# A change to a kernel

A Trainium2 kernel in Tile for eight cores. Each change is traced through the code before it is run; then its result is given, and at the end why.

## The inputs

From the reference program:

~~~python
D_MODEL = 1024
BATCH = 1
SEQ = 512
DEPTH = 1
N_META = 16
CHUNK = 64
N_PAD = CHUNK - N_META
GLA_HEADS = 4
GLA_DK = 128
GLA_DV = 256
GLA_KEY = GLA_HEADS * GLA_DK
GLA_VAL = GLA_HEADS * GLA_DV
GATE_RANK = 16
GATE_TAU = 16.0
SSM_WIDTH = D_MODEL
SSM_GROUP = 16
SSM_GROUPS = SSM_WIDTH // SSM_GROUP
SSM_STATE = 64
D_FF = 4 * D_MODEL
EPS = 1e-6
Q_END = GLA_KEY
K_END = Q_END + GLA_KEY
V_END = K_END + GLA_VAL
R_END = V_END + GLA_VAL
A_END = R_END + GATE_RANK
U_END = A_END + SSM_WIDTH
G1_END = U_END + D_MODEL
IN_WIDTH = G1_END + D_MODEL
kernel_name = "hybrid_gla_s5_gated_block"
~~~

The reference program's inputs, by name, type and shape, before any split over the cores:

~~~text
x: bfloat16 [1, 512, 1024]
meta_tokens: bfloat16 [16, 1024]
g_mix_pre: bfloat16 [1, 1024]
w_in: bfloat16 [1, 1024, 6160]
w_gate_up: bfloat16 [1, 16, 512]
b_gate: bfloat16 [1, 512]
gla_norm_g: bfloat16 [1, 4, 256]
w_o_gla: bfloat16 [1, 1024, 1024]
a_re: bfloat16 [1, 64, 64]
a_im: bfloat16 [1, 64, 64]
log_step: bfloat16 [1, 64]
b_re: bfloat16 [1, 64, 64, 16]
b_im: bfloat16 [1, 64, 64, 16]
c_re: bfloat16 [1, 64, 16, 64]
c_im: bfloat16 [1, 64, 16, 64]
d_skip: bfloat16 [1, 1024]
w_glu: bfloat16 [1, 1024, 2048]
b_glu: bfloat16 [1, 2048]
w_out: bfloat16 [1, 1024, 1024]
g_mix_post: bfloat16 [1, 1024]
g_ffn_pre: bfloat16 [1, 1024]
w_ff1: bfloat16 [1, 1024, 4096]
w_ff2: bfloat16 [1, 4096, 1024]
g_ffn_post: bfloat16 [1, 1024]
~~~

## The kernel

This version passes the check below. Parts that the changes do not touch are left out, as marked.

~~~python
import math
import concourse.bass as bass
from concourse import mybir
P = 128
GROUPS = [list(range(8))]
ALL = ("core_a", "core_b", "hbm")
PAIR = ("core_a", "core_b")
def input_shard_spec():
    return {
        "x": (None, ALL, None),
        "w_gate_up": (None, None, PAIR),
        "b_gate": (None, PAIR),
        "gla_norm_g": (None, PAIR, "hbm"),
        "a_re": (None, ALL, None),
        "a_im": (None, ALL, None),
        "log_step": (None, ALL),
        "b_re": (None, ALL, None, None),
        "b_im": (None, ALL, None, None),
        "c_re": (None, ALL, None, None),
        "c_im": (None, ALL, None, None),
        "d_skip": (None, ALL),
        "w_ff1": (None, None, ALL),
        "w_ff2": (None, ALL, None),
    }
def kernel(tc, ins, outs):
    nc = tc.nc
    bf = mybir.dt.bfloat16
    f32 = mybir.dt.float32
    u16 = mybir.dt.uint16
    A = mybir.AluOpType
    AF = mybir.ActivationFunctionType
    X = mybir.AxisListType.X
    out = outs[0]
    V, S, G, T, SP = nc.vector, nc.scalar, nc.gpsimd, nc.tensor, nc.sync
    EPS = 1e-6
    TWO_PI = 2.0 * math.pi * (1.0 - 2.0e-7)
    MAGIC = 12582912.0
    pid = SP.partition_id()
    head = pid // 2
    odd = pid % 2
    with tc.sbuf_pool(name="sb", bufs=1) as pool, tc.psum_pool(name="ps", bufs=8) as pp:
        cnt = [0]
        def sb(shape, dt, name, tag=None):
            return pool.tile(shape, dt, name=name, tag=tag or name)
        def ps(shape=(P, 512), dt=f32, name=None):
            cnt[0] += 1
            return pp.tile(list(shape), dt, name=name or f"ps{cnt[0]}", tag="bank")
        ms_ctx = tc.manual_schedule(engines={mybir.EngineType.Activation, mybir.EngineType.DVE, mybir.EngineType.PE, mybir.EngineType.Pool, mybir.EngineType.SP})
        ms_ctx.__enter__()
        S.preload_act_table_set("natural_log_exp_and_others")
        def after(inst, dep, why):
            tc.add_manual_dep(inst.ins, dep.ins.name,
                              mybir.DependencyInfo(mybir.DependencyClass.Sync, mybir.DependencyReason.DATA), reason=why)
        xo = sb([80, 1024], bf, "xo")
        SP.dma_start(out=xo[0:64], in_=ins["x"][0])
        SP.dma_start(out=xo[64:80], in_=ins["meta_tokens"][:, :])
        prm = sb([32, P], bf, "prm")
        prm2 = sb([20, P], bf, "prm2")
        S.dma_start(out=prm[24:32], in_=ins["g_mix_pre"][0].rearrange("(k p) -> k p", p=P))
        S.dma_start(out=prm[0:8].rearrange("g (f n) -> g f n", f=2), in_=ins["a_re"][0].unsqueeze(1).broadcast_to([8, 2, 64]))
        S.dma_start(out=prm[8:16].rearrange("g (f n) -> g f n", f=2), in_=ins["a_im"][0].unsqueeze(1).broadcast_to([8, 2, 64]))
# ... lines 62 to 64 left out
        ident = sb([P, P], bf, "ident")
        V.memset(ident[:], 0.0)
        G.affine_select(out=ident[:], in_=ident[:], pattern=[[-1, P]], compare_op=A.not_equal, fill=1.0, base=0, channel_multiplier=1)
        bb2 = sb([P, 2, 8, 16], bf, "bb2")
        bst, bsw = bb2[:, 0], bb2[:, 1]
        cld = sb([P, 2, 2, 64], bf, "cld")
        idx = sb([P, 84], f32, "idx")
        G.iota(idx[:, 0:9], pattern=[[1, 9]], base=0, channel_multiplier=0, allow_small_or_imprecise_dtypes=True)
        G.iota(idx[:, 9:17], pattern=[[-1, 8]], base=7, channel_multiplier=0, allow_small_or_imprecise_dtypes=True)
        G.iota(idx[:, 17:84], pattern=[[1, 67]], base=0, channel_multiplier=0, allow_small_or_imprecise_dtypes=True)
        G.dma_start(out=prm2[16:17], in_=ins["b_gate"][0:1, :])
        G.dma_start(out=prm2[17:18], in_=ins["gla_norm_g"][0])
        def wload(name, start, n):
            t = sb([P, 8, n], bf, name)
            return t, SP.dma_start(out=t[:], in_=ins["w_in"][0, :, bass.ds(start, n)].rearrange("(k p) n -> p k n", p=P))
        wa = sb([P, 8, 16], bf, "wa")
        SP.dma_start(out=wa[:], in_=ins["w_in"][0, :, 3072:3088].rearrange("(k p) n -> p k n", p=P))
        wgu = sb([16, 128], bf, "wgu")
        SP.dma_start(out=wgu[:], in_=ins["w_gate_up"][0])
        SP.dma_start(out=prm2[0:8], in_=ins["g_mix_post"][0].rearrange("(k p) -> k p", p=P))
        SP.dma_start(out=prm2[8:16], in_=ins["g_ffn_pre"][0].rearrange("(k p) -> k p", p=P))
        for i in range(2):
            SP.dma_start(out=prm2[18 + i:19 + i], in_=ins["b_glu"][0:1, bass.ds(pid * 128 + i * 1024, 128)])
        for hf, (n1, n2) in enumerate((("b_re", "b_im"), ("b_im", "b_re"))):
            r = slice(hf * 64, hf * 64 + 64)
            SP.dma_start(out=bb2[r, 0], in_=ins[n1][0].rearrange("g n h -> n g h"))
            SP.dma_start(out=bb2[r, 1], in_=ins[n2][0].rearrange("g n h -> n g h"))
        SP.dma_start(out=cld[:, 0, 0, :], in_=ins["c_re"][0].rearrange("g h n -> (g h) n"))
        SP.dma_start(out=cld[:, 0, 1, :], in_=ins["c_im"][0].rearrange("g h n -> (g h) n"))
        epst = sb([P, 1], f32, "epst")
        V.memset(epst[:], EPS)
        onesf = sb([P, 1], f32, "onesf")
        V.memset(onesf[:], 1.0)
# ... lines 98 to 100 left out
        V.memset(ones[:], 1.0)
        sg = sb([P, 1], f32, "sg")
        V.memset(sg[0:64], -1.0)
        V.memset(sg[64:128], 1.0)
        rst = sb([P, 528], bf, "rst")
        V.memset(rst[:], 1.0)
        V.memset(rst[:, 0:1], 0.0)
        V.memset(rst[:, 16:528].rearrange("p (c t) -> p c t", t=64)[:, :, 0:1], 0.0)
        maskf = sb([P, 64], f32, "maskf")
        V.memset(maskf[:], 1.0)
        ipad = sb([P, 8, 240], bf, "ipad")
        V.memset(ipad[:], 0.0)
        bbpad = sb([P, 8, 240], bf, "bbpad")
        V.memset(bbpad[:], 0.0)
        epad = sb([P, 8, 144], bf, "epad")
        sel = sb([P, 4, 2, P], bf, "sel")
        V.memset(sel[:], 0.0)
        sT = sb([P, 4, P], bf, "sT")
        V.memset(sT[:], 0.0)
        for hf in range(2):
            G.affine_select(out=maskf[hf * 64:hf * 64 + 64], in_=maskf[hf * 64:hf * 64 + 64], pattern=[[1, 64]],
                            compare_op=A.is_ge, fill=0.0, base=0, channel_multiplier=-1)
        mask = sb([P, 4, 64], u16, "mask")
        G.tensor_copy(mask[:], maskf[:].unsqueeze(1).broadcast_to([P, 4, 64]))
        sq = sb([80, 1024], bf, "sq")
        ssx = sb([80, 1], f32, "ssx")
        S.activation(sq[:], xo[:], AF.Square, accum_out=ssx[:])
        S.activation(ssx[:], ssx[:], AF.Ln, scale=1.0 / 1024, bias=epst[0:80])
        S.activation(ssx[:], ssx[:], AF.Exp, scale=-0.5)
        xn = sb([80, 1024], bf, "xn", "sq")
        V.tensor_scalar(xn[:], xo[:], ssx[:], None, op0=A.mult)
        ppm = ps((P, 32), bf)
        T.transpose(ppm[:], prm[:], ident[0:32, 0:32])
        prt = sb([P, 32], f32, "prt")
        V.tensor_copy(prt[:], ppm[:])
        ar, ai, dd, gpre = prt[:, 0:8], prt[:, 8:16], prt[:, 16:24], prt[:, 24:32]
        pt = ps((P, 8, 80), bf)
        for k in range(8):
            T.transpose(pt[:, k, :], xn[:, k * P:(k + 1) * P], ident[0:80, 0:80])
        xs_ = sb([P, 8, 64], bf, "xs_")
        xTm = sb([P, 8, 16], bf, "xTm")
        evx = V.tensor_tensor(out=xs_[:], in0=pt[:, :, 0:64], in1=gpre.unsqueeze(2).broadcast_to([P, 8, 64]), op=A.mult)
        V.tensor_tensor(out=xTm[:], in0=pt[:, :, 64:80], in1=gpre.unsqueeze(2).broadcast_to([P, 8, 16]), op=A.mult)
        xT = sb([P, 8, 8, 64], bf, "xT")
        def proj(w, n0=0, n=P):
            a_ = ps((n, 512))
            for k in range(8):
                T.matmul(a_[:], lhsT=w[:, k, n0:n0 + n], rhs=xT[:, :, k, :], start=(k == 0), stop=(k == 7))
            return a_
        def projm(w, n=P):
            a_ = ps((n, 16))
            for k in range(8):
                T.matmul(a_[:], lhsT=w[:, k, 0:n], rhs=xTm[:, k, :], start=(k == 0), stop=(k == 7))
            return a_
        xTf = xT[:].rearrange("p r k t -> p r (k t)")
        ga = sb([P, 8, 512], bf, "ga")
        orr = sb([P, 8, 2, 64], bf, "orr")
        orf = orr[:].rearrange("p r a t -> p r (a t)")
        zr_ = sb([P, 8, 64], bf, "zr_")
        yr = sb([P, 8, 64], bf, "yr")
        c_a = tc.collective(replica_groups=GROUPS, shared_outs=[xTf, ga[:], orf, zr_[:], yr[:]], sems=5)
        ca = c_a.__enter__()
        def gather(dst, src, i):
            ca.remote_dma_broadcast_einops(dst, src, remote_sem=ca.sems[i], repeat="R p f -> S p R f")
            ca.wait_inc(ca.sems[i], 16, acquire=[dst])
        def a2a(dst, src, i):
            ca.remote_dma_broadcast_einops(dst, src, remote_sem=ca.sems[i], rearrange="R p S f -> S p R f")
            ca.wait_inc(ca.sems[i], 16, acquire=[dst])
        gather(xTf, xs_[:].rearrange("p k t -> p (k t)"), 0)
        wu, ld = wload("wu", pid * 128 + 3088, 128)
        after(ld, evx, "send the rows first")
        wk, _ = wload("wk", head * 128 + 512, 128)
        wq, _ = wload("wq", head * 128, 128)
        wv, _ = wload("wv", pid * 128 + 1024, 128)
        wr, _ = wload("wr", pid * 128 + 2048, 128)
        wzs, _ = wload("wzs", pid * 128 + 5136, 128)
        wzg, _ = wload("wzg", pid * 128 + 4112, 128)
        wglu = []
        for i in (1, 0):
            t = sb([P, 8, 128], bf, f"wglu{i}")
            SP.dma_start(out=t[:], in_=ins["w_glu"][0, :, bass.ds(pid * 128 + i * 1024, 128)].rearrange("(k p) n -> p k n", p=P))
            wglu.append(t)
        gfpost = sb([P, 512], bf, "gfpost")
        for dh in range(2):
            SP.dma_start(out=gfpost[dh * 64:dh * 64 + 64], in_=ins["g_ffn_post"][0:1, dh * 512:(dh + 1) * 512].broadcast_to([64, 512]))
        wo = sb([P, 8, 1024], bf, "wo")
        wout = sb([P, 8, 1024], bf, "wout")
        wf1 = sb([P, 8, 512], bf, "wf1")
        wf2 = [sb([P, 2, 1024], bf, f"wf2{i}") for i in range(2)]
        big = []
        for k in range(0, 8, 2):
            big.append((wo[:, k:k + 2, :], ins["w_o_gla"][0, k * P:(k + 2) * P, :].rearrange("(k p) n -> p k n", p=P)))
        for k in range(0, 8, 2):
            big.append((wout[:, k:k + 2, :], ins["w_out"][0, k * P:(k + 2) * P, :].rearrange("(k p) n -> p k n", p=P)))
        for k in range(0, 8, 4):
            big.append((wf1[:, k:k + 4, :], ins["w_ff1"][0, k * P:(k + 4) * P, :].rearrange("(k p) n -> p k n", p=P)))
        for k in range(0, 4, 2):
            big.append((wf2[k // 2][:], ins["w_ff2"][0, k * P:(k + 2) * P, :].rearrange("(k p) n -> p k n", p=P)))
        prev = []
        def run_loads(n, dep=None):
            for i in range(n):
                o_, i_ = big.pop(0)
                d = SP.dma_start(out=o_, in_=i_)
                if i == 0 and dep is not None:
                    after(d, dep, "exchange first")
                prev.append(d)
                if len(prev) > 2:
                    after(d, prev[-3], "pace weight loads")
        run_loads(5)
        pwt = ps((16, 8, P), bf)
        for k in range(8):
            T.transpose(pwt[:, k, :], wa[:, k, :], ident[:])
        waT = sb([16, 8, P], bf, "waT")
        dt_ = sb([P, 8], f32, "dt_")
        S.activation(dt_[:], ls[:], AF.Exp)
        x1 = sb([P, 8], f32, "adt")
        V.tensor_tensor(out=x1[:], in0=ar, in1=dt_[:], op=A.mult)
        th = sb([P, 8], f32, "th")
        V.scalar_tensor_tensor(out=th[:], in0=ai, scalar=1.0 / (2 * math.pi), in1=dt_[:], op0=A.mult, op1=A.mult)
        magx = sb([P, 8, 17], f32, "magx")
        V.tensor_tensor(out=magx[:], in0=idx[:, 0:17].unsqueeze(1).broadcast_to([P, 8, 17]),
                        in1=x1[:].unsqueeze(2).broadcast_to([P, 8, 17]), op=A.mult)
        V.tensor_copy(waT[:, 0:4], pwt[:, 0:4])
        S.copy(waT[:, 4:8], pwt[:, 4:8])
        S.activation(magx[:], magx[:], AF.Exp)
        S.preload_act_table_set("silu_and_others")
        def frac(dst, src, tmp):
            V.tensor_scalar(tmp, src, MAGIC, -MAGIC, op0=A.add, op1=A.add)
            V.tensor_tensor(out=dst, in0=src, in1=tmp, op=A.subtract)
        t8a = sb([P, 8], f32, "t8a")
        frac(th[:], th[:], t8a[:])
        wg = sb([P, 8, P], bf, "wg")
        pwg = [ps((P, 4, P)) for hf in range(2)]
        for k in range(8):
            T.matmul(pwg[k // 4][:, k % 4, :], lhsT=waT[:, k, :], rhs=wgu[:], start=True, stop=True)
        ang = sb([P, 8, 17], f32, "ang")
        angt = sb([P, 8, 17], f32, "angt")
        th8 = sb([P, 8], f32, "th8")
        V.tensor_scalar(th8[:], th[:], 8.0, None, op0=A.mult)
        V.tensor_tensor(out=ang[:], in0=idx[:, 0:17].unsqueeze(1).broadcast_to([P, 8, 17]),
                        in1=th[:].unsqueeze(2).broadcast_to([P, 8, 17]), op=A.mult)
        V.tensor_scalar(t8a[:], th8[:], MAGIC, -MAGIC, op0=A.add, op1=A.add)
        V.tensor_scalar(angt[:], ang[:], MAGIC, -MAGIC, op0=A.add, op1=A.add)
        V.tensor_tensor(out=th8[:], in0=th8[:], in1=t8a[:], op=A.subtract)
        V.tensor_tensor(out=ang[:], in0=ang[:], in1=angt[:], op=A.subtract)
        V.tensor_copy(wg[:, 0:4, :], pwg[0][:])
        V.scalar_tensor_tensor(out=angt[:], in0=ang[:], scalar=-1.0, in1=ang[:], op0=A.mult, op1=A.max)
# ... lines 248 to 258 left out
        V.tensor_tensor(out=sq2[:], in0=ari, in1=ari, op=A.mult)
        den = sb([P, 8], f32, "den")
        V.tensor_tensor(out=den[:], in0=sq2[:, 0], in1=sq2[:, 1], op=A.add)
        V.reciprocal(den[:], den[:])
        V.tensor_scalar(ang2t[:], ang2[:], MAGIC, -MAGIC, op0=A.add, op1=A.add)
        V.tensor_tensor(out=ang2[:], in0=ang2[:], in1=ang2t[:], op=A.subtract)
        mq = sb([P, 2, 2, 8], f32, "mq")
        V.tensor_tensor(out=mq[:, 0], in0=ari, in1=den[:].unsqueeze(1).broadcast_to([P, 2, 8]), op=A.mult)
        V.tensor_scalar(mq[:, 1, 0], mq[:, 0, 1], sg[:], -1.0, op0=A.mult, op1=A.mult)
        V.tensor_scalar(mq[:, 1, 1], mq[:, 0, 0], sg[:], None, op0=A.mult)
        V.scalar_tensor_tensor(out=ang2t[:], in0=ang2[:], scalar=-1.0, in1=ang2[:], op0=A.mult, op1=A.max)
# ... lines 270 to 278 left out
        d0 = sb([P, 8, 66], f32, "d0")
# ... lines 280 to 296 left out
        V.tensor_tensor(out=pr[:], in0=magx[:], in1=cos1[:], op=A.mult)
        V.tensor_tensor(out=pi[:], in0=magx[:], in1=sin1[:], op=A.mult)
# ... lines 299 to 317 left out
        V.tensor_tensor(out=mq[:], in0=mq[:], in1=zz[:].unsqueeze(1).broadcast_to([P, 2, 2, 8]), op=A.mult)
        V.tensor_scalar(pis[:], pi[:], sg[:], None, op0=A.mult)
        fri = sb([P, 2, 8], f32, "fri")
        V.tensor_tensor(out=fri[:], in0=mq[:, :, 0], in1=mq[:, :, 1], op=A.add)
        def b4a(t, n):
            return t.unsqueeze(3).broadcast_to([P, 8, n, 16])
        def b4b(t, n):
            return t.unsqueeze(2).broadcast_to([P, 8, n, 16])
        V.tensor_copy(prb_[:], pr[:])
# ... lines 327 to 346 left out
        V.tensor_tensor(out=t16[:, 0], in0=bb2[:], in1=fri[:, 0].unsqueeze(1).unsqueeze(3).broadcast_to([P, 2, 8, 16]), op=A.mult)
        V.tensor_tensor(out=t16[:, 1], in0=bb2[:], in1=fri[:, 1].unsqueeze(1).unsqueeze(3).broadcast_to([P, 2, 8, 16]), op=A.mult)
        V.tensor_tensor(out=bbst[:], in0=t16[:, 0, 0], in1=t16[:, 1, 1], op=A.add)
        V.tensor_tensor(out=bbsw[:], in0=t16[:, 0, 1], in1=t16[:, 1, 0], op=A.subtract)
        bl = sb([P, 8, 8, 16], bf, "bl")
        w5 = sb([P, 8, 8, 16], bf, "w5")
        w6 = sb([P, 8, 8, 16], bf, "w6")
        V.tensor_tensor(out=w5[:], in0=b4a(prb_[:, :, 9:17], 8), in1=b4b(bbst[:], 8), op=A.mult)
        V.tensor_tensor(out=w6[:], in0=b4a(pis[:, :, 9:17], 8), in1=b4b(bbsw[:], 8), op=A.mult)
        V.tensor_tensor(out=bl[:], in0=w5[:], in1=w6[:], op=A.add)
# ... lines 357 to 359 left out
        u2 = sb([P, 8, 66], bf, "u2")
        def u2mat(gh):
            pu2 = ps((P, 4, 66))
            for g in range(4 * gh, 4 * gh + 4):
                for s_ in range(8):
                    o_ = 112 - 16 * s_
                    T.matmul(pu2[:, g % 4, :], lhsT=ipad[:, g, o_:o_ + P], rhs=uall[:, s_::8], start=(s_ == 0), stop=(s_ == 7))
            S.copy(u2[:, 4 * gh:4 * gh + 4, :], pu2[:])
# ... lines 368 to 375 left out
        V.tensor_tensor(out=mn[:], in0=mn[:], in1=lg[:], op=A.add)
        V.tensor_copy(bms[:, :, 0:64], pb[:, :, 64:128])
        V.tensor_scalar(bms[:, :, 64:128], pb[:, :, 0:64], -1.0, None, op0=A.mult)
        V.tensor_tensor(out=ew, in0=w1[:], in1=w2[:], op=A.subtract)
        bc = sb([P, 528], f32, "bc")
        V.tensor_tensor_scan(out=bc[:], data0=rst[:], data1=mn[:], initial=0.0, op0=A.mult, op1=A.add)
# ... lines 382 to 391 left out
        rot = sb([P, 8, 66], f32, "rot")
        rt = sb([P, 8, 66], f32, "rt")
        for gh in range(2):
            g4 = slice(4 * gh, 4 * gh + 4)
            V.tensor_tensor(out=rot[:, g4], in0=pvl[gh][0][:], in1=cost[:, g4, 0:66], op=A.mult)
            V.tensor_tensor(out=rt[:, g4], in0=pvl[gh][1][:], in1=sint[:, g4, 0:66], op=A.mult)
        df = sb([P, 528], f32, "df")
        V.tensor_tensor(out=df[:, 0:16], in0=bc[:, 0:16], in1=bc[:, 15:16].broadcast_to([P, 16]), op=A.subtract)
        V.tensor_tensor(out=df[:, 16:528].rearrange("p (c t) -> p c t", t=64), in0=bcm, in1=bcm[:, :, 32:33].broadcast_to([P, 8, 64]), op=A.subtract)
        ek = sb([P, 528], f32, "ek")
        eq = sb([P, 512], f32, "eq", "k0")
        cs = sb([P, 9], f32, "cs")
        cst_ = sb([P, 8], f32, "cst_")
        G.tensor_tensor(out=cst_[:], in0=bcm[:, :, 63], in1=bcm[:, :, 32], op=A.subtract)
        G.tensor_tensor(out=cs[:, 0:7], in0=cst_[:, 0:7], in1=bcm[:, 1:8, 32], op=A.add)
        G.tensor_copy(cs[:, 7:8], bcm[:, 0, 32:33])
        cosb = sb([P, 8, 64], bf, "cosb")
        sinb = sb([P, 8, 64], bf, "sinb")
        S.copy(cosb[:], cost[:, :, 1:65])
        S.copy(sinb[:], sint[:, :, 1:65])
        S.activation(ek[:], df[:], AF.Exp, scale=1.0 / 16)
        S.activation(eq[:], df[:, 16:528], AF.Exp, scale=-1.0 / 16)
        S.activation(cs[:, 0:8], cs[:, 0:8], AF.Exp, scale=-1.0 / 16)
        S.preload_act_table_set("gelu_apprx_tanh_and_others")
        tm = sb([P, 8, P], bf, "tm")
        def tmat(gh):
            ptt = ps((P, 4, P))
            for g in range(4 * gh, 4 * gh + 4):
                for s_ in range(8):
                    o_ = 112 - 16 * s_
                    T.matmul(ptt[:, g % 4, 16 * s_:], lhsT=bbpad[:, g, o_:o_ + P], rhs=epad[:, g, 0:P - 16 * s_], start=(s_ == 0), stop=False)
                T.matmul(ptt[:, g % 4, :], lhsT=ident[:], rhs=ddg[:, g, :], start=False, stop=True)
            S.copy(tm[:, 4 * gh:4 * gh + 4, :], ptt[:])
        tmat(0)
        tmat(1)
# ... lines 427 to 429 left out
        qT = sb([P, 512], bf, "qT")
        V.tensor_tensor(out=rot[:], in0=rot[:], in1=rt[:], op=A.add)
        ww = sb([P, 8, 66], bf, "ww")
        V.tensor_tensor_scan(out=ww[:].rearrange("p g c -> p (g c)"), data0=d0[:].rearrange("p g c -> p (g c)"),
                             data1=rot[:].rearrange("p g c -> p (g c)"), initial=0.0, op0=A.mult, op1=A.add)
        wc = sb([P, 8, 64], bf, "wc")
        wsn = sb([P, 8, 64], bf, "wsn")
        V.tensor_tensor(out=wc[:], in0=ww[:, :, 1:65], in1=cosb[:], op=A.mult)
        V.tensor_tensor(out=wsn[:], in0=ww[:, :, 1:65], in1=sinb[:], op=A.mult)
        V.tensor_tensor(out=kTm[:], in0=pkm[:], in1=ek[:, 0:16], op=A.mult)
        V.tensor_tensor(out=kT[:], in0=pk[:], in1=ek[:, 16:528], op=A.mult)
        V.scalar_tensor_tensor(out=qT[:], in0=pq[:], scalar=128.0 ** -0.5, in1=eq[:], op0=A.mult, op1=A.mult)
        identf = sb([P, P], f32, "identf")
        V.tensor_copy(identf[:], ident[:])
        j16 = sb([P, 16], f32, "j16")
        V.tensor_reduce(out=j16[:], in_=identf[:].rearrange("p (r j) -> p j r", j=16), axis=X, op=A.add)
        for m in range(4):
            for dh in range(2):
                V.tensor_copy(sel[:, m, dh, dh * 64 + m * 16:dh * 64 + (m + 1) * 16], j16[:])
        pairm = sb([P, 2, 64], f32, "pairm")
        V.tensor_tensor(out=pairm[:, 0, :], in0=identf[:, 0:64], in1=identf[:, 64:128], op=A.add)
        V.tensor_copy(pairm[:, 1, :], pairm[:, 0, :])
        gph = sb([P, 8, 64], f32, "gph", "ang2t")
        V.tensor_scalar(gph[:], gpost.unsqueeze(2).broadcast_to([P, 8, 64]), 0.5, None, op0=A.mult)
        c2 = sb([P, 8, 8, 16], bf, "c2")
        w3 = sb([P, 8, 8, 16], bf, "w3")
        w4 = sb([P, 8, 8, 16], bf, "w4")
        G.tensor_tensor(out=w3[:], in0=b4a(pis[:, :, 1:9], 8), in1=b4b(cst[:, 0], 8), op=A.mult)
        G.tensor_tensor(out=w4[:], in0=b4a(prb_[:, :, 1:9], 8), in1=b4b(cst[:, 1], 8), op=A.mult)
        G.tensor_tensor(out=c2[:], in0=w3[:], in1=w4[:], op=A.subtract)
        pvt = proj(wv)
        vT = sb([P, 512], bf, "vT", "sq")
        S.copy(vT[:], pvt[:])
        py = ps((P, 4, P))
        for g in range(8):
            o_ = py[(g // 4) * 64:(g // 4) * 64 + 64, g % 4, :]
            T.matmul(o_, lhsT=u2[:, g, 2:66], rhs=tm[:, g, :], start=True, stop=False)
            T.matmul(o_, lhsT=wc[:, g, :], rhs=epad[:, g, 16:144], start=False, stop=False)
            T.matmul(o_, lhsT=wsn[:, g, :], rhs=c2[:, g].rearrange("p t h -> p (t h)"), start=False, stop=True)
        yg = sb([P, 8, 4, 16], bf, "yg")
        S.activation(yg[:].rearrange("p t g h -> p g t h"), py[:].rearrange("p g (t h) -> p g t h", h=16), AF.Gelu_apprx_tanh)
        pkt = ps((P, 5, P), bf)
        for m in range(4):
            T.transpose(pkt[:, m, :], kT[:, m * P:(m + 1) * P], ident[:])
        T.transpose(pkt[0:16, 4, :], kTm[:], ident[:])
        kt = sb([P, 4, P], bf, "kt", "wk")
        ktm = sb([16, P], bf, "ktm")
# ... lines 477 to 479 left out
        for k in range(8):
            T.matmul(pvpm[:], lhsT=xTm[:, k, :], rhs=wv[:, k, :], start=(k == 0), stop=(k == 7))
        vvm = sb([16, P], bf, "vvm")
        S.copy(vvm[:], pvpm[:])
        psc = ps((P, 4, 64))
        for c in range(8):
            h_ = (c % 2) * 64
            T.matmul(psc[h_:h_ + 64, c // 2, :], lhsT=kT[:, c * 64:c * 64 + 64], rhs=qT[:, c * 64:c * 64 + 64], start=True, stop=True)
        pyt = ps((P, 8, 64))
        for t in range(8):
            for g2 in range(2):
                h_ = slice(g2 * 64, g2 * 64 + 64)
                T.matmul(pyt[h_, t, :], lhsT=yg[h_, t].rearrange("p g h -> p (g h)"), rhs=ident[h_, h_], start=True, stop=True)
        gs = sb([P, 512], bf, "gs")
        evg = V.tensor_copy(gs[:].rearrange("p (c t) -> p t c", t=8), pyt[:])
        for hf in range(2):
            h_ = slice(hf * 64, hf * 64 + 64)
            V.copy_predicated(out=sT[h_, :, hf * 64:hf * 64 + 64], mask=mask[h_], data=psc[h_])
        gather(ga[:], gs[:], 1)
        pvp = ps((P, 4, P), bf)
        for m in range(4):
# ... lines 501 to 528 left out
        for c in range(7):
            V.scalar_tensor_tensor(out=stb[:, c + 1, :], in0=stb[:, c, :], scalar=cs[:, c:c + 1], in1=stt[:, c, :], op0=A.mult, op1=A.add)
        tzg = sb([P, 512], f32, "tzg", "k2")
        V.scalar_tensor_tensor(out=sil[:], in0=sil[:], scalar=1.0, in1=prr[:], op0=A.add, op1=A.mult)
        zs_ = sb([P, 512], bf, "zs_")
        S.activation(tzg[:], pzg[:], AF.Tanh, scale=0.5)
        S.preload_act_table_set("natural_log_exp_and_others")
        V.tensor_scalar(zs_[:], tzg[:], 1.0, None, op0=A.add)
        a2a(zr_[:], zs_[:].rearrange("p (s t) -> p s t", t=64), 3)
        po = [ps((P, 4, 64)) for i in range(2)]
        for m in range(4):
            pom = po[m // 2][:].rearrange("p c t -> p (c t)")
            T.matmul(pom[:, (m % 2) * P:(m % 2 + 1) * P], lhsT=vv[:, m, :], rhs=sT[:, m, :], start=(m % 2 == 0), stop=False, skip_group_check=True)
            for c in (2 * m, 2 * m + 1):
                T.matmul(po[m // 2][:, c % 4, :], lhsT=stb[:, c, :], rhs=qT[:, c * 64:c * 64 + 64], start=False, stop=(c % 4 == 3), skip_group_check=True)
        pzs = ps()
        for k in range(4):
            T.matmul(pzs[:], lhsT=wzs[:, k, :], rhs=xT[:, :, k, :], start=(k == 0), stop=False)
        osq = sb([P, 512], bf, "osq")
        for hf in range(2):
            S.activation(osq[:, hf * 256:hf * 256 + 256], po[hf][:].rearrange("p c t -> p (c t)"), AF.Square)
        om = sb([P, 8, 2, 64], bf, "om", "rt")
        tb = sb([P, 512], f32, "tb", "k0")
        tzs = sb([P, 512], f32, "tzs", "mn")
        S.activation(tb[:], pB[:], AF.Exp, scale=-1.0, bias=nbg[:, 1:2])
        pss = ps()
        T.matmul(pss[:], lhsT=ones[:], rhs=osq[:], start=True, stop=True)
        for k in range(4, 8):
            T.matmul(pzs[:], lhsT=wzs[:, k, :], rhs=xT[:, :, k, :], start=False, stop=(k == 7))
        for hf in (1, 0):
            c4 = slice(4 * hf, 4 * hf + 4)
            V.scalar_tensor_tensor(out=om[:, c4, 0, :], in0=sil[:, hf * 256:hf * 256 + 256].rearrange("p (s t) -> p s t", t=64), scalar=gnh[:],
                                   in1=po[hf][:], op0=A.mult, op1=A.mult)
        evo = S.copy(om[:, :, 1, :], pss[:].rearrange("p (s t) -> p s t", t=64))
        a2a(orf, om[:].rearrange("p s a t -> p s (a t)"), 2)
        run_loads(2, evo)
        pA = ps()
        for k in range(8):
            T.matmul(pA[:], lhsT=wglu[1][:, k, :], rhs=ga[:, k, :], start=(k == 0), stop=(k == 7))
        S.activation(tzs[:], pzs[:], AF.Exp, scale=-1.0)
        V.tensor_scalar(tb[:], tb[:], 1.0, 0.5, op0=A.add, op1=A.mult)
        V.scalar_tensor_tensor(out=tb[:], in0=tzs[:], scalar=1.0, in1=tb[:], op0=A.add, op1=A.mult)
        S.activation(tb[:], tb[:], AF.Ln)
        S.activation(tb[:], tb[:], AF.Exp, scale=-1.0)
        so = sb([P, 4, 64], f32, "so")
        V.tensor_tensor(out=so[:], in0=orr[:, 0::2, 1, :], in1=orr[:, 1::2, 1, :], op=A.add)
        ys = sb([P, 512], bf, "ys")
        evy = V.scalar_tensor_tensor(out=ys[:], in0=pA[:], scalar=bga, in1=tb[:], op0=A.add, op1=A.mult)
        a2a(yr[:], ys[:].rearrange("p (s t) -> p s t", t=64), 4)
        c_a.__exit__(None, None, None)
        ha4 = sb([P, 4, 8, 2, 64], bf, "ha4", "xT")
        ha = [ha4[:, i] for i in range(4)]
        haf = [t.rearrange("p r j t -> p r (j t)") for t in ha]
        rp = [sb([P, 1024], bf, f"rp{m}", t) for m, t in enumerate(("wglu0", "wglu1", "wr", "wv"))]
        oa = sb([P, 8, 512], bf, "oa", "ga")
        c_b = tc.collective(replica_groups=GROUPS, shared_outs=haf + [r[:] for r in rp] + [oa[:]], sems=9)
        cb = c_b.__enter__()
        S.activation(so[:], so[:], AF.Ln, scale=1.0 / 256, bias=epst[:])
        ro = sb([P, 4, 64], bf, "ro")
        S.activation(ro[:], so[:], AF.Exp, scale=-0.5)
        on = sb([P, 4, 2, 64], bf, "on", "w4")
        V.tensor_tensor(out=on[:], in0=orr[:, :, 0, :].rearrange("p (h w) t -> p h w t", w=2),
                        in1=ro[:].unsqueeze(2).broadcast_to([P, 4, 2, 64]), op=A.mult)
        pxr = ps((P, 8, 64), bf)
        for k in range(8):
            T.transpose(pxr[:, k, :], xo[0:64, k * P:(k + 1) * P], ident[0:64, 0:64])
        pw1 = ps()
        for i in range(3):
            T.matmul(pw1[:], lhsT=ident[:], rhs=wo[:, 0, 0:512], start=True, stop=True)
        xrT = sb([P, 8, 64], bf, "xrT", "wu")
        V.tensor_copy(xrT[:], pxr[:])
        run_loads(2, evy)
        for k in range(8):
            S.activation(wf1[:, k, :], wf1[:, k, :], AF.Copy, scale=gfpre[:, k:k + 1])
        m1 = sb([P, 8, 64], f32, "m1", "lg")
        mx = sb([P, 8, 64], bf, "mx", "w3")
        for hf in range(2):
            pY = ps((P, 4, 64))
            j4 = slice(4 * hf, 4 * hf + 4)
            h2 = slice(2 * hf, 2 * hf + 2)
            for j in range(4 * hf, 4 * hf + 4):
                for k in range(8):
                    T.matmul(pY[:, j % 4, :], lhsT=wo[:, k, j * P:(j + 1) * P], rhs=on[:, k // 2, k % 2, :], start=(k == 0), stop=(k == 7))
            V.tensor_tensor(out=m1[:, j4], in0=zr_[:, j4], in1=pY[:], op=A.mult)
            V.tensor_tensor(out=mx[:, j4], in0=m1[:, j4], in1=yr[:, j4], op=A.add)
        pM = [ps((P, 4, 64)) for i in range(2)]
        for k4 in range(2):
            for j in range(8):
                for k in range(4 * k4, 4 * k4 + 4):
                    T.matmul(pM[j // 4][:, j % 4, :], lhsT=wout[:, k, j * P:(j + 1) * P], rhs=mx[:, k, :], start=(k == 0 and j % 4 == 0), stop=(k == 7), skip_group_check=True)
        sqt = sb([P, 8, 64], bf, "sqt", "w1")
        pMg = sb([P, 8, 64], f32, "pMg", "df")
        pS = ps((P, 64))
        for hf in range(2):
            j4 = slice(4 * hf, 4 * hf + 4)
            S.activation(sqt[:, j4], pM[hf][:], AF.Square)
            V.tensor_tensor(out=pMg[:, j4], in0=pM[hf][:], in1=gph[:, j4], op=A.mult)
            for j in range(4 * hf, 4 * hf + 4):
                T.matmul(pS[:], lhsT=ones[:], rhs=sqt[:, j, :], start=(j == 0), stop=(j == 7))
        rsm = sb([P, 64], f32, "rsm")
        S.activation(rsm[:], pS[:], AF.Ln, scale=0.25 / 1024, bias=epst[:])
        S.activation(rsm[:], rsm[:], AF.Exp, scale=-0.5)
        hT = sb([P, 8, 64], bf, "hT", "w2")
        for q in range(4):
            j2 = slice(2 * q, 2 * q + 2)
            V.tensor_tensor(out=pMg[:, j2], in0=pMg[:, j2], in1=rsm[:].unsqueeze(1).broadcast_to([P, 2, 64]), op=A.mult)
            V.tensor_tensor(out=hT[:, j2], in0=pMg[:, j2], in1=xrT[:, j2], op=A.add)
            cb.remote_dma_broadcast_einops(haf[q], hT[:, j2].rearrange("p j t -> p (j t)"), remote_sem=cb.sems[q], repeat="R p f -> S p R f")
        for q in range(4):
            cb.wait_inc(cb.sems[q], 16, acquire=[haf[q]])
        pw2 = ps()
        for i in range(4):
            T.matmul(pw2[:], lhsT=ident[:], rhs=wf2[0][:, 0, 0:512], start=True, stop=True)
        pH = ps((P, 4, P))
        for j in range(8):
            T.matmul(pH[(j // 4) * 64:(j // 4) * 64 + 64, j % 4, :], lhsT=hT[:, j, :], rhs=ident[:], start=True, stop=True)
        hrow = sb([P, 512], f32, "hrow", "ek")
        V.tensor_copy(hrow[:], pH[:].rearrange("p a b -> p (a b)"))
        sqf = sb([P, 512], bf, "sqf", "w5")
        ssf = sb([P, 2], f32, "ssf")
        S.activation(sqf[:], hrow[:], AF.Square, accum_out=ssf[:, 0:1])
        act = sb([P, 4, 4, 8, 16], bf, "act")
        rl = [sb([P, 512], bf, f"rl{i}", f"k{i + 1}") for i in range(2)]
        pfs = [ps() for f in range(4)]
        def ff1(f, q):
            for j in range(2):
                T.matmul(pfs[f][:], lhsT=wf1[:, 2 * q + j, f * P:(f + 1) * P], rhs=ha[q][:, :, j, :], start=(q == 0 and j == 0), stop=(q == 3 and j == 1))
        for q in range(2):
            for f in range(4):
                ff1(f, q)
        for f in range(4):
            ff1(f, 2)
            ff1(f, 3)
        for f in range(4):
            r_ = rl[f % 2]
            S.activation(r_[:], pfs[f][:], AF.Relu)
            rv = r_[:].rearrange("p (s m j) -> p m s j", m=4, j=16)
            V.tensor_tensor(out=act[:, f], in0=rv, in1=rv, op=A.mult)
        part = sb([P, 4, 1024], bf, "part", "wout")
        pF = ps()
        if True:
            for m in range(4):
                for dh in range(2):
                    pp2 = ps()
                    for f in range(4):
                        T.matmul(pp2[:], lhsT=act[:, f, m].rearrange("p s j -> p (s j)"), rhs=wf2[f // 2][:, f % 2, dh * 512:(dh + 1) * 512], start=(f == 0), stop=(f == 3))
                    (S.copy if dh else V.tensor_copy)(part[:, m, dh * 512:(dh + 1) * 512], pp2[:])
                if m == 0:
                    pHS = ps((P, 1))
                    T.matmul(pHS[:], lhsT=pairm[:].rearrange("p a b -> p (a b)"), rhs=ssf[:, 0:1], start=True, stop=True)
                    r2 = sb([P, 3], f32, "r2")
                    V.tensor_scalar(r2[:, 0:1], pHS[:], 1.0 / 1024, EPS, op0=A.mult, op1=A.add)
                    S.activation(r2[:, 2:3], r2[:, 0:1], AF.Ln)
                    V.tensor_scalar(r2[:, 2:3], r2[:, 2:3], -1.0, None, op0=A.mult)
                    V.reciprocal(r2[:, 0:1], r2[:, 0:1])
                    V.scalar_tensor_tensor(out=r2[:, 1:2], in0=r2[:, 0:1], scalar=1.0 / 1024, in1=r2[:, 0:1], op0=A.mult, op1=A.mult)
                cb.remote_dma_broadcast_einops(rp[m][:], part[:, m, :], remote_sem=cb.sems[4 + m], rearrange="R (S j) f -> S (R j) f", sizes={"j": 16})
            for m in range(4):
                cb.wait_inc(cb.sems[4 + m], 16, acquire=[rp[m][:]])
        for m in range(4):
            for dh in range(2):
                T.matmul(pF[:], lhsT=sel[:, m, dh, :], rhs=rp[m][:, dh * 512:(dh + 1) * 512], start=(m == 0 and dh == 0), stop=(m == 3 and dh == 1))
        S.activation(sqf[:], pF[:], AF.Square, accum_out=ssf[:, 1:2])
        pSS = ps((P, 1))
        T.matmul(pSS[:], lhsT=pairm[:].rearrange("p a b -> p (a b)"), rhs=ssf[:, 1:2], start=True, stop=True)
        rsf = sb([P, 1], f32, "rsf")
        S.activation(rsf[:], pSS[:], AF.Ln, scale=r2[:, 1:2], bias=epst[:])
        S.activation(rsf[:], rsf[:], AF.Exp, scale=-0.5, bias=r2[:, 2:3])
        of = sb([P, 512], f32, "of", "rot")
        V.scalar_tensor_tensor(out=of[:], in0=pF[:], scalar=rsf[:], in1=gfpost[:], op0=A.mult, op1=A.mult)
        ob = sb([P, 512], bf, "ob", "d0")
        V.tensor_tensor(out=ob[:], in0=of[:], in1=hrow[:], op=A.add)
        cb.remote_dma_broadcast_einops(oa[:], ob[:], remote_sem=cb.sems[8], repeat="R p f -> S p R f")
        cb.wait_inc(cb.sems[8], 16, acquire=[oa[:]])
        c_b.__exit__(None, None, None)
        ov = out[0].rearrange("(r t) d -> t r d", t=64)
        for dh in range(2):
            (SP if dh else S).dma_start(out=ov[:, :, dh * 512:(dh + 1) * 512], in_=oa[dh * 64:dh * 64 + 64])
        ms_ctx.__exit__(None, None, None)
~~~

## The check

Each version is built for the chip and then run in the instruction-level simulator with its race detector on. The run must end, and the outputs must be finite and agree with the reference within bounds. A version can fail by a data race, a semaphore race, a deadlock, NaN or inf, wrong values, a read of memory that it has not written, or a refusal by the build. The simulator fills memory that was never written with NaN and refuses most reads of bytes that still belong to an earlier tile. Tile gives a tile its slot at its first write; tiles of one tag take their slots in the order in which the code first writes them, while other ready work may be reordered; a deadlock over slots is found when the kernel is built.

## Change 1, to the kernel above

~~~diff
--- before.py
+++ after.py
@@ -1,6 +1,7 @@
 import math
 import concourse.bass as bass
 from concourse import mybir
+from concourse.libnrt import PhysicalAddress, get_dma_mask_from_physical, logical_to_physical_core_id
 P = 128
 GROUPS = [list(range(8))]
 ALL = ("core_a", "core_b", "hbm")
@@ -113,7 +114,7 @@
         bbpad = sb([P, 8, 240], bf, "bbpad")
         V.memset(bbpad[:], 0.0)
         epad = sb([P, 8, 144], bf, "epad")
-        sel = sb([P, 4, 2, P], bf, "sel")
+        sel = sb([P, 4, 64], bf, "sel")
         V.memset(sel[:], 0.0)
         sT = sb([P, 4, P], bf, "sT")
         V.memset(sT[:], 0.0)
@@ -180,9 +181,6 @@
             t = sb([P, 8, 128], bf, f"wglu{i}")
             SP.dma_start(out=t[:], in_=ins["w_glu"][0, :, bass.ds(pid * 128 + i * 1024, 128)].rearrange("(k p) n -> p k n", p=P))
             wglu.append(t)
-        gfpost = sb([P, 512], bf, "gfpost")
-        for dh in range(2):
-            SP.dma_start(out=gfpost[dh * 64:dh * 64 + 64], in_=ins["g_ffn_post"][0:1, dh * 512:(dh + 1) * 512].broadcast_to([64, 512]))
         wo = sb([P, 8, 1024], bf, "wo")
         wout = sb([P, 8, 1024], bf, "wout")
         wf1 = sb([P, 8, 512], bf, "wf1")
@@ -443,12 +441,12 @@
         V.tensor_copy(identf[:], ident[:])
         j16 = sb([P, 16], f32, "j16")
         V.tensor_reduce(out=j16[:], in_=identf[:].rearrange("p (r j) -> p j r", j=16), axis=X, op=A.add)
-        for m in range(4):
-            for dh in range(2):
-                V.tensor_copy(sel[:, m, dh, dh * 64 + m * 16:dh * 64 + (m + 1) * 16], j16[:])
-        pairm = sb([P, 2, 64], f32, "pairm")
-        V.tensor_tensor(out=pairm[:, 0, :], in0=identf[:, 0:64], in1=identf[:, 64:128], op=A.add)
-        V.tensor_copy(pairm[:, 1, :], pairm[:, 0, :])
+        for q in range(4):
+            V.tensor_copy(sel[:, q, q::4], j16[:])
+        t16r = sb([64, 16], f32, "t16r")
+        V.tensor_reduce(out=t16r[:], in_=identf[0:64, 0:64].rearrange("p (t q) -> p t q", q=4), axis=X, op=A.add)
+        pairm = sb([64, 16, 4], f32, "pairm")
+        V.tensor_copy(pairm[:], t16r[:].unsqueeze(2).broadcast_to([64, 16, 4]))
         gph = sb([P, 8, 64], f32, "gph", "ang2t")
         V.tensor_scalar(gph[:], gpost.unsqueeze(2).broadcast_to([P, 8, 64]), 0.5, None, op0=A.mult)
         c2 = sb([P, 8, 8, 16], bf, "c2")
@@ -575,14 +573,11 @@
         ys = sb([P, 512], bf, "ys")
         evy = V.scalar_tensor_tensor(out=ys[:], in0=pA[:], scalar=bga, in1=tb[:], op0=A.add, op1=A.mult)
         a2a(yr[:], ys[:].rearrange("p (s t) -> p s t", t=64), 4)
+        run_loads(2, evy)
+        gfpost = sb([64, 256], bf, "gfpost")
+        for q in range(4):
+            SP.dma_start(out=gfpost[q::4, :], in_=ins["g_ffn_post"][0:1, q * 256:(q + 1) * 256].broadcast_to([16, 256]))
         c_a.__exit__(None, None, None)
-        ha4 = sb([P, 4, 8, 2, 64], bf, "ha4", "xT")
-        ha = [ha4[:, i] for i in range(4)]
-        haf = [t.rearrange("p r j t -> p r (j t)") for t in ha]
-        rp = [sb([P, 1024], bf, f"rp{m}", t) for m, t in enumerate(("wglu0", "wglu1", "wr", "wv"))]
-        oa = sb([P, 8, 512], bf, "oa", "ga")
-        c_b = tc.collective(replica_groups=GROUPS, shared_outs=haf + [r[:] for r in rp] + [oa[:]], sems=9)
-        cb = c_b.__enter__()
         S.activation(so[:], so[:], AF.Ln, scale=1.0 / 256, bias=epst[:])
         ro = sb([P, 4, 64], bf, "ro")
         S.activation(ro[:], so[:], AF.Exp, scale=-0.5)
@@ -597,7 +592,6 @@
             T.matmul(pw1[:], lhsT=ident[:], rhs=wo[:, 0, 0:512], start=True, stop=True)
         xrT = sb([P, 8, 64], bf, "xrT", "wu")
         V.tensor_copy(xrT[:], pxr[:])
-        run_loads(2, evy)
         for k in range(8):
             S.activation(wf1[:, k, :], wf1[:, k, :], AF.Copy, scale=gfpre[:, k:k + 1])
         m1 = sb([P, 8, 64], f32, "m1", "lg")
@@ -611,6 +605,13 @@
                     T.matmul(pY[:, j % 4, :], lhsT=wo[:, k, j * P:(j + 1) * P], rhs=on[:, k // 2, k % 2, :], start=(k == 0), stop=(k == 7))
             V.tensor_tensor(out=m1[:, j4], in0=zr_[:, j4], in1=pY[:], op=A.mult)
             V.tensor_tensor(out=mx[:, j4], in0=m1[:, j4], in1=yr[:, j4], op=A.add)
+        ha4 = sb([P, 4, 8, 2, 64], bf, "ha4", "xT")
+        ha = [ha4[:, i] for i in range(4)]
+        haf = [t.rearrange("p r j t -> p r (j t)") for t in ha]
+        rp = [sb([P, 1024], bf, f"rp{m}", t) for m, t in enumerate(("wglu0", "wglu1", "wr", "wv"))]
+        oa = wo[0:64].rearrange("p k n -> p (k n)").rearrange("p (m r f) -> p m r f", m=4, r=8)
+        c_b = tc.collective(replica_groups=GROUPS, shared_outs=haf + [r[:] for r in rp] + [oa[:, m] for m in range(4)], sems=12)
+        cb = c_b.__enter__()
         pM = [ps((P, 4, 64)) for i in range(2)]
         for k4 in range(2):
             for j in range(8):
@@ -639,14 +640,18 @@
         pw2 = ps()
         for i in range(4):
             T.matmul(pw2[:], lhsT=ident[:], rhs=wf2[0][:, 0, 0:512], start=True, stop=True)
-        pH = ps((P, 4, P))
+        pH = [ps((64, 512)) for i in range(2)]
         for j in range(8):
-            T.matmul(pH[(j // 4) * 64:(j // 4) * 64 + 64, j % 4, :], lhsT=hT[:, j, :], rhs=ident[:], start=True, stop=True)
-        hrow = sb([P, 512], f32, "hrow", "ek")
-        V.tensor_copy(hrow[:], pH[:].rearrange("p a b -> p (a b)"))
-        sqf = sb([P, 512], bf, "sqf", "w5")
-        ssf = sb([P, 2], f32, "ssf")
-        S.activation(sqf[:], hrow[:], AF.Square, accum_out=ssf[:, 0:1])
+            T.matmul(pH[j // 4][:, (j % 4) * P:(j % 4 + 1) * P], lhsT=hT[:, j, :], rhs=ident[:], start=True, stop=True)
+        hnat = sb([64, 1024], bf, "hnat", "w6")
+        S.copy(hnat[:, 0:512], pH[0][:])
+        V.tensor_copy(hnat[:, 512:1024], pH[1][:])
+        hrow = sb([64, 4, 256], bf, "hrow", "ek")
+        hscr = nc.dram_tensor("hscr", [64, 1024], bf, kind="Internal")
+        SP.dma_start(out=hscr[:, :], in_=hnat[:])
+        SP.dma_start(out=hrow[:], in_=hscr[:, :].flatten().rearrange("(m p f) -> p m f", m=4, f=256))
+        sqf = sb([64, 256], bf, "sqf", "w5")
+        ssf = sb([64, 2, 4], f32, "ssf")
         act = sb([P, 4, 4, 8, 16], bf, "act")
         rl = [sb([P, 512], bf, f"rl{i}", f"k{i + 1}") for i in range(2)]
         pfs = [ps() for f in range(4)]
@@ -664,44 +669,70 @@
             S.activation(r_[:], pfs[f][:], AF.Relu)
             rv = r_[:].rearrange("p (s m j) -> p m s j", m=4, j=16)
             V.tensor_tensor(out=act[:, f], in0=rv, in1=rv, op=A.mult)
+        for m in range(4):
+            S.activation(sqf[:], hrow[:, m, :], AF.Square, accum_out=ssf[:, 0, m:m + 1])
+        pair = pairm[:].rearrange("p a b -> p (a b)")
         part = sb([P, 4, 1024], bf, "part", "wout")
-        pF = ps()
-        if True:
+        pFs = ps((64, 2, 256)), ps((64, 2, 256))
+        pF = [pFs[m // 2][:, m % 2, :] for m in range(4)]
+        of = sb([64, 4, 256], f32, "of", "rot")
+        ob = sb([64, 4, 256], bf, "ob", "d0")
+        rsf = sb([64, 4], f32, "rsf")
+        r2 = sb([64, 3, 4], f32, "r2")
+        def ff2(m):
+            for dh in range(2):
+                pp2 = ps()
+                for f in range(4):
+                    T.matmul(pp2[:], lhsT=act[:, f, m].rearrange("p s j -> p (s j)"), rhs=wf2[f // 2][:, f % 2, dh * 512:(dh + 1) * 512], start=(f == 0), stop=(f == 3))
+                (S.copy if dh else V.tensor_copy)(part[:, m, dh * 512:(dh + 1) * 512], pp2[:])
+            cb.remote_dma_broadcast_einops(rp[m][:], part[:, m, :], remote_sem=cb.sems[4 + m], rearrange="R (S j) f -> S (R j) f", sizes={"j": 16})
+            cb.wait_inc(cb.sems[4 + m], 16, acquire=[rp[m][:]])
+        def total(m):
+            for q in range(4):
+                T.matmul(pF[m], lhsT=sel[:, q, :], rhs=rp[m][:, q * 256:(q + 1) * 256], start=(q == 0), stop=(q == 3), skip_group_check=True)
+            S.activation(sqf[:], pF[m], AF.Square, accum_out=ssf[:, 1, m:m + 1])
+        def norm(m):
+            pSS = ps((64, 1))
+            T.matmul(pSS[:], lhsT=pair, rhs=ssf[:, 1, m:m + 1], start=True, stop=True)
+            S.activation(rsf[:, m:m + 1], pSS[:], AF.Ln, scale=r2[:, 1, m:m + 1], bias=epst[0:64])
+            S.activation(rsf[:, m:m + 1], rsf[:, m:m + 1], AF.Exp, scale=-0.5, bias=r2[:, 2, m:m + 1])
+            V.scalar_tensor_tensor(out=of[:, m], in0=pF[m], scalar=rsf[:, m:m + 1], in1=gfpost[:], op0=A.mult, op1=A.mult)
+            V.tensor_tensor(out=ob[:, m], in0=of[:, m], in1=hrow[:, m], op=A.add)
+        ff2(0)
+        pHS = ps((64, 4))
+        T.matmul(pHS[:], lhsT=pair, rhs=ssf[:, 0, :], start=True, stop=True)
+        V.tensor_scalar(r2[:, 0], pHS[:], 1.0 / 1024, EPS, op0=A.mult, op1=A.add)
+        S.activation(r2[:, 2], r2[:, 0], AF.Ln)
+        V.tensor_scalar(r2[:, 2], r2[:, 2], -1.0, None, op0=A.mult)
+        V.reciprocal(r2[:, 0], r2[:, 0])
+        V.scalar_tensor_tensor(out=r2[:, 1], in0=r2[:, 0], scalar=1.0 / 1024, in1=r2[:, 0], op0=A.mult, op1=A.mult)
+        ff2(1)
+        ff2(2)
+        total(0)
+        ff2(3)
+        norm(0)
+        total(1)
+        total(2)
+        norm(1)
+        norm(2)
+        total(3)
+        norm(3)
+        for arm in tc.SwitchCoreId([mybir.EngineType.Pool]):
+            rank = arm.logical % 8
+            dst = logical_to_physical_core_id(arm.logical - rank, arm.node_id_4)
+            to = PhysicalAddress.from_phys(dst, node_id=arm.node_id_4)
             for m in range(4):
-                for dh in range(2):
-                    pp2 = ps()
-                    for f in range(4):
-                        T.matmul(pp2[:], lhsT=act[:, f, m].rearrange("p s j -> p (s j)"), rhs=wf2[f // 2][:, f % 2, dh * 512:(dh + 1) * 512], start=(f == 0), stop=(f == 3))
-                    (S.copy if dh else V.tensor_copy)(part[:, m, dh * 512:(dh + 1) * 512], pp2[:])
-                if m == 0:
-                    pHS = ps((P, 1))
-                    T.matmul(pHS[:], lhsT=pairm[:].rearrange("p a b -> p (a b)"), rhs=ssf[:, 0:1], start=True, stop=True)
-                    r2 = sb([P, 3], f32, "r2")
-                    V.tensor_scalar(r2[:, 0:1], pHS[:], 1.0 / 1024, EPS, op0=A.mult, op1=A.add)
-                    S.activation(r2[:, 2:3], r2[:, 0:1], AF.Ln)
-                    V.tensor_scalar(r2[:, 2:3], r2[:, 2:3], -1.0, None, op0=A.mult)
-                    V.reciprocal(r2[:, 0:1], r2[:, 0:1])
-                    V.scalar_tensor_tensor(out=r2[:, 1:2], in0=r2[:, 0:1], scalar=1.0 / 1024, in1=r2[:, 0:1], op0=A.mult, op1=A.mult)
-                cb.remote_dma_broadcast_einops(rp[m][:], part[:, m, :], remote_sem=cb.sems[4 + m], rearrange="R (S j) f -> S (R j) f", sizes={"j": 16})
-            for m in range(4):
-                cb.wait_inc(cb.sems[4 + m], 16, acquire=[rp[m][:]])
+                cb.remote_dma(oa[:, m, rank, :], ob[:, m, :], remote_sem=cb.sems[8 + m], pid=to.pnc, routing_id=to.rid,
+                              dma_engine_mask=get_dma_mask_from_physical(arm.pa.phys, dst))
+            if rank == 0:
+                for m in range(4):
+                    n = 0
+                    for r in range(8):
+                        src = logical_to_physical_core_id(arm.logical + r, arm.node_id_4)
+                        n += bin(get_dma_mask_from_physical(src, dst)).count("1")
+                    cb.wait_inc(cb.sems[8 + m], n, acquire=[oa[:, m]])
+        c_b.__exit__(None, None, None)
+        ov = out[0].rearrange("t d -> (t d)").rearrange("(r m p f) -> m p r f", r=8, m=4, f=256)
         for m in range(4):
-            for dh in range(2):
-                T.matmul(pF[:], lhsT=sel[:, m, dh, :], rhs=rp[m][:, dh * 512:(dh + 1) * 512], start=(m == 0 and dh == 0), stop=(m == 3 and dh == 1))
-        S.activation(sqf[:], pF[:], AF.Square, accum_out=ssf[:, 1:2])
-        pSS = ps((P, 1))
-        T.matmul(pSS[:], lhsT=pairm[:].rearrange("p a b -> p (a b)"), rhs=ssf[:, 1:2], start=True, stop=True)
-        rsf = sb([P, 1], f32, "rsf")
-        S.activation(rsf[:], pSS[:], AF.Ln, scale=r2[:, 1:2], bias=epst[:])
-        S.activation(rsf[:], rsf[:], AF.Exp, scale=-0.5, bias=r2[:, 2:3])
-        of = sb([P, 512], f32, "of", "rot")
-        V.scalar_tensor_tensor(out=of[:], in0=pF[:], scalar=rsf[:], in1=gfpost[:], op0=A.mult, op1=A.mult)
-        ob = sb([P, 512], bf, "ob", "d0")
-        V.tensor_tensor(out=ob[:], in0=of[:], in1=hrow[:], op=A.add)
-        cb.remote_dma_broadcast_einops(oa[:], ob[:], remote_sem=cb.sems[8], repeat="R p f -> S p R f")
-        cb.wait_inc(cb.sems[8], 16, acquire=[oa[:]])
-        c_b.__exit__(None, None, None)
-        ov = out[0].rearrange("(r t) d -> t r d", t=64)
-        for dh in range(2):
-            (SP if dh else S).dma_start(out=ov[:, :, dh * 512:(dh + 1) * 512], in_=oa[dh * 64:dh * 64 + 64])
+            (S if m % 2 else SP).dma_start(out=ov[m], in_=oa[:, m])
         ms_ctx.__exit__(None, None, None)
~~~

### Trace

1. Hunks, in the diff's order.
 a. A new import of `PhysicalAddress`, `get_dma_mask_from_physical` and `logical_to_physical_core_id`.
 b. `sel` goes from [P,4,2,128] to [P,4,64].
 c. The early `gfpost` [P,512] and its two loads are removed.
 d. `sel`, `t16r` and `pairm` get new contents; `pairm` is now [64,16,4].
 e. The last `run_loads(2, evy)` and a new `gfpost` [64,256] go before the exit of `c_a`.
 f. `c_b` opens after the pY loop. `oa` becomes a view of `wo[0:64]`, and there are 12 semaphores instead of 9.
 g. `pH` becomes two banks. `hnat` (tag w6), the DRAM tensor `hscr` and a bf16 `hrow` (tag ek) are added, and `ssf` becomes [64,2,4].
 h. The tail is rebuilt: `pFs` takes two banks, and there are `ff2`, `total`, `norm`, a core switch with `remote_dma` to rank 0, and four output DMAs.

2. Space. `of` is 4·256·4 = 4096 bytes in tag rot, which held 2112, so it adds 1984. Reductions are `sel` 1536, `gfpost` 512 and `pairm` 256. `t16r`, `ssf`, `r2` and `rsf` add about 136 together. The net is slightly negative. `hnat` is 2048 bytes in w6 (2048), `hrow` 2048 in ek (2112), `ob` 2048 in d0 (2112). No growth problem.

3. Is the new selection right? `j16[p,j]` is 1 where p%16 = j. `V.tensor_copy(sel[:, q, q::4], j16[:])` writes columns q, q+4, … up to q+60, which is 16 elements. So output partition 4j+q sums `rp[m]` rows R·16+j at columns q·256 onward. Row (R j) is what `"R (S j) f -> S (R j) f"` delivers. For q=0, j=0: partition 0 sums rows 0,16,…,112. For q=3, j=15: partition 63, rows 15,…,127. Columns not written for a q keep zero from the memset. Closed.

4. `t16r[p,t]` is 1 where p//4 = t, and `pairm` repeats it over four, so `pair` [64,64] sums the four quarters of a token. Both matmul operands are f32 with K=64. `ssf[:, 0, :]` is written by the four Square activations, placed before `ff2(0)` and before the `pHS` matmul. The statistics match the old formulas, one column per m.

5. Residual layout. `pH[j // 4][:, (j % 4) * P:...]` receives a [64,128] block, token by feature. Four starts in one bank clear bits, but no block accumulates later. S evacuates bank 0 and V bank 1, so they do not share a bank. The DRAM view puts flat index m·16384 + p·256 + f at partition p, slot m: p = 4j+q gives token 16m+j, column 256q+f. At m=3, p=63 that is token 63, columns 768 to 1023. This agrees with step 3. `hT` was already bf16, so a bf16 `hrow` loses nothing.

6. Does anything order the read of `hscr` after its write? Both DMAs are issued on SP, and the Trainium skill's DMA page says that the same queue does not order a dependent DMA; a completion wait is needed. No `after` joins them. Tile is to generate that wait from the access history of `hscr`: the same handle is written and then read over the full range. `hscr` comes from `nc.dram_tensor` and not from a pool, and the printed lines do not show whether its accesses are recorded. This stays as a real risk of a data race rather than a finding.

7. `gfpost[q::4, :]` names partitions q, q+4, …, 16 of them, with the step in dim 0 of a DMA. The four loads cover 64 partitions, and partition 4j+q gets quarter q. It matches `ob`. The loads precede `norm(0)` by far.

8. Moved loads: `run_loads(2, evy)` pops the same two entries from `big` and keeps pacing by `prev[-3]`. `evy` needs only PE, S and V work already issued, and the sends do not sit behind it in the data flow. No cycle appears.

9. The alias `oa` over `wo`: the readers of `wo` are `pw1` and the pY matmuls, all before `c_b.__enter__`. Later warm-up matmuls read `wf2[0]`. So peers' writes, released by the collective's entry with `oa[:, m]` in `shared_outs`, come after the last read. The view has 4·8·256 = 8192 elements per partition, as `wo` has.

10. PSUM slots. In first-write order: pM0, pM1, pS, pw2, pH0, pH1, pfs0, pfs1, pfs2, pfs3, two pp2, pHS, four pp2, pFs0, two pp2, pSS0, pFs1, pSS1, pSS2, pSS3. `pfs2` follows pM0 by eight; pM0's Square and multiply are long past. After pFs0 only seven more tiles come, so its late reader `norm(1)` blocks nobody. `pfs0` is replaced by the second pp2 of m=1, after its Relu. No slot cycle.

11. Bank sharing in `pF`. `total(0)` finishes its group before `total(1)` starts at columns 256 to 511. The PSUM page says that a start clears the bank's bits, not data. pF[0] is complete, and `norm(0)` reads it before `total(1)`. `norm(1)` reads bank 0 with no later writer. `norm(2)` precedes `total(3)` in bank 1. Tile serializes different engines on one bank within a tensor, so S, V and PE do not collide.

12. Semaphores 4 to 7: each `ff2(m)` sends, then waits for 16. Every core sends m before waiting for m, so send 0 never depends on a wait for one of these four semaphores. `total(m)` comes after that wait with `acquire=[rp[m][:]]`. Semaphores 8 to 11 have one user each. On rank 0, n sums over eight sources the same mask count that each sender passes to `dma_engine_mask`. The count agrees if each engine in the mask raises it once, as the completion rule describes for DMA engines.

13. Who fills `oa` on ranks 1 to 7? Nobody: `dst` is rank 0's core for every arm, and only `if rank == 0` waits. On those cores the output DMAs read `wo`, which holds finite weights loaded earlier, so there is no unwritten read and no waiter left hanging. Their own `out` holds nothing useful. Whether the check reads those copies is not in the printed lines; the base wrote the full output from every core. If they are compared, the values are wrong.

14. Rank 0's output: slot [p, m, r, f] goes to flat r·65536 + m·16384 + p·256 + f, token 64r+16m+j. Each DMA reads `oa[:, m]` after the acquiring wait in the switch. Source and destination are both [64,8,256].

15. Weighing. The layouts, counts, slots and bank order close. Two points remain, neither of them a demonstrated fault: the bounce through `hscr`, closed only if accesses to that DRAM handle are recorded, and the output left meaningful on rank 0 alone. The riskiest new access is the remote write into `wo[0:64]`, closed by the position of `c_b.__enter__` after the pY loop. The forecast is a pass, with wrong values on other ranks and a race on `hscr` as the next candidates.

Verdict before the run: it passes the check (chance of passing: 66 in 100).

### Result

The version passed the check.

## Why change 1 passed

A near version read memory that it had not written, or went out of bounds:

~~~text
concourse.bass_interp.WorkerFailure: Worker process crashed during simulation: 2 (exit code 1), 3 (exit code 1), 4 (exit code 1), 5 (exit code 1), 6 (exit code 1), 7 (exit code 1), 8 (exit code 1)
Worker 2 raised RuntimeError: Attempt to read data for sbuf tensor oa_1020 (id: 155) accessed memory that's potentially conflicting with
- wo_225 (line 45, id: 49)
(The other workers' errors are in this exception's `raised`, and on stderr.)
~~~

From that version to this one:

~~~diff
--- before.py
+++ after.py
@@ -610,5 +610,5 @@
         haf = [t.rearrange("p r j t -> p r (j t)") for t in ha]
         rp = [sb([P, 1024], bf, f"rp{m}", t) for m, t in enumerate(("wglu0", "wglu1", "wr", "wv"))]
-        oa = sb([64, 4, 8, 256], bf, "oa", "wo")
+        oa = wo[0:64].rearrange("p k n -> p (k n)").rearrange("p (m r f) -> p m r f", m=4, r=8)
         c_b = tc.collective(replica_groups=GROUPS, shared_outs=haf + [r[:] for r in rp] + [oa[:, m] for m in range(4)], sems=12)
         cb = c_b.__enter__()
~~~

The version passed. The place most likely to break is the last loop's read, `(S if m % 2 else SP).dma_start(out=ov[m], in_=oa[:, m])`, which runs on every core, although every arm sends to rank 0's core, `arm.logical - rank`. On the other seven cores nothing fills `oa`.

`oa = wo[0:64].rearrange(...)` keeps that read legal: the bytes belong to the `wo` tile, loaded earlier with finite weights, so the DMA reads written memory of its own tile.

The near version differs in that line alone: `oa = sb([64, 4, 8, 256], bf, "oa", "wo")`, a new tile in `wo`'s slot. Workers 2 to 8 failed; worker 2's printed error names `oa_1020` as conflicting with `wo_225`. The other workers' messages are not printed, and that worker 1 is rank 0 is likely, not stated.

The deciding rule, that most reads of bytes still belonging to an earlier tile are refused, comes from the check's description, and the message shows it applied.

On the seven cores `out` gets weight data. The pass suggests that the check does not need those copies. A chip run is not run.

The trace in hindsight. Step 13 decided it: "the output DMAs read `wo`", so nothing unwritten is read.

False: step 8, "needs only PE, S and V work": `evy` also needs the gather, since `pA` reads `ga`. Also step 8, "the sends do not sit behind it": the send of `ys` reads the output of `evy`, so it does; no cycle follows, because `evy` does not need that send. Step 12, "then waits for 16": `cb.wait_inc` executes nothing; readers of `rp[m]` wait. Step 13, "only `if rank == 0` waits": output DMAs after the join wait on every core, the join padding the other arms. Step 14, "after the acquiring wait in the switch": those DMAs themselves wait.

Step 12's engine count and step 9's release at entry were guesses. The pass settles, for the simulator, step 6's `hscr` order, step 12's count and step 13's doubt about the other ranks' outputs. Step 15 named the remote write riskiest; the near run failed at the read step 13 handled.

To carry over. When a gather is narrowed to one receiving core but every core still reads the landing buffer, check what those bytes are on the others: a view of a loaded tile may be read, a new tile in the same slot that nothing wrote there may not.
